# A change to a kernel

A Trainium2 kernel in Tile. Each change is traced through the code before it is run; then its result is given, and at the end why.

## The inputs

From the reference program:

~~~python
D_MODEL = 1024
BATCH = 1
SEQ = 4096
DEPTH = 1
DEC_BATCH = 8
DEC_SEQ = 8
PAST_LEN = 4096
PAGE_SIZE = 128
HEAD_DIM = 64
ATTN_HEADS = D_MODEL // 128
KV_HEADS = max(1, ATTN_HEADS // 4)
Q_PER_KV = ATTN_HEADS // KV_HEADS
ATTN_DIM = ATTN_HEADS * HEAD_DIM
KV_DIM = KV_HEADS * HEAD_DIM
WINDOW = 128
ATTN_BLOCK = WINDOW
MEM_HEADS = 4
MEM_DIM = MEM_HEADS * HEAD_DIM
N_MEM = 256
CONV_DIM = D_MODEL - ATTN_DIM - MEM_DIM
CONV_W = 3
CONV_BUF = CONV_W - 1
MIX_DIM = CONV_DIM + ATTN_DIM + MEM_DIM
IN_DIM = 4 * CONV_DIM + 2 * ATTN_DIM + 2 * KV_DIM + 2 * MEM_DIM
RMS_EPS = 1e-6
kernel_name = "hymba_conv_swa_sink_memxattn_step"
_drawn_inputs = setup_inputs
def setup_inputs(seed: int = 0) -> dict:
    key = jax.random.key(seed)
    ks = jax.random.split(key, 20)
    f32 = jnp.float32
    nrm = lambda k, shp, sc: jax.random.normal(k, shp, f32) * sc
    return {
        "x_prompt": nrm(ks[0], (BATCH, SEQ, D_MODEL), 1.0),
        "x_sample": nrm(ks[1], (DEC_BATCH, DEC_SEQ, D_MODEL), 1.0),
        "mem_prompt": nrm(ks[2], (BATCH, N_MEM, D_MODEL), 1.0),
        "cache_win_k": nrm(ks[3], (DEPTH, DEC_BATCH, WINDOW, KV_HEADS, HEAD_DIM), 1.0),
        "cache_win_v": nrm(ks[4], (DEPTH, DEC_BATCH, WINDOW, KV_HEADS, HEAD_DIM), 1.0),
        "state_conv": nrm(ks[5], (DEPTH, DEC_BATCH, CONV_BUF, CONV_DIM), 1.0),
        "cache_mem_k": nrm(ks[6], (DEPTH, DEC_BATCH, N_MEM, MEM_HEADS, HEAD_DIM), 1.0),
        "cache_mem_v": nrm(ks[7], (DEPTH, DEC_BATCH, N_MEM, MEM_HEADS, HEAD_DIM), 1.0),
        "norm_pre": 1.0 + nrm(ks[8], (DEPTH, D_MODEL), 0.05),
        "norm_post": 1.0 + nrm(ks[9], (DEPTH, D_MODEL), 0.05),
        "norm_mem": 1.0 + nrm(ks[10], (DEPTH, D_MODEL), 0.05),
        "w_in": nrm(ks[11], (DEPTH, D_MODEL, IN_DIM), D_MODEL ** -0.5),
        "conv_w": nrm(ks[12], (DEPTH, CONV_W, CONV_DIM), CONV_W ** -0.5),
        "attn_sinks": nrm(ks[13], (DEPTH, ATTN_HEADS), 0.5),
        "w_mem_kv": nrm(ks[14], (DEPTH, D_MODEL, 2 * MEM_DIM), D_MODEL ** -0.5),
        "w_out": nrm(ks[15], (DEPTH, MIX_DIM, D_MODEL), MIX_DIM ** -0.5),
    }
def setup_inputs(seed=0):
    import zlib
    import numpy as np
    out = dict(_drawn_inputs(seed))
    spreads = {}
    factors = {'attn_sinks': 8.0}
    for name, (base, spread) in spreads.items():
        noise = np.random.default_rng([zlib.crc32(name.encode()), seed]).standard_normal(out[name].shape)
        drawn = base * np.exp(spread * noise) if base else spread * noise
        out[name] = jnp.asarray(drawn.astype(out[name].dtype))
    for name, factor in factors.items():
        out[name] = (out[name] * factor).astype(out[name].dtype)
    return out
~~~

## The kernel

This version passes the check below. Parts that the changes do not touch are left out, as marked.

~~~python
from contextlib import ExitStack
import concourse.bass as bass
import concourse.tile as tile
from concourse import mybir
from concourse.masks import make_identity
from concourse._compat import with_exitstack
F32 = mybir.dt.float32
F32R = mybir.dt.float32r
U8 = mybir.dt.uint8
AF = mybir.ActivationFunctionType
ALU = mybir.AluOpType
AX = mybir.AxisListType
P = 128
D = 1024
KT = D // P
KH = KT // 2
HD = 64
NS = 64
NB = 8
NT = 4096 + NS
HW = 260
NBLK = NT // (2 * HW)
CT = 256
NCH = 4096 // CT
EPS = 1e-6
SCALE = 0.125
NEG = -3.0e38
PRODUCTS = (("A11", "B11"), ("A12", "B21"), ("S2", "T2"), ("S3", "T3"), ("S1", "T1"), ("S4", "B22"), ("A22", "T4"))
NP_ = len(PRODUCTS)
PHASES = (((8, 9), (14, 15), (16, 17), (12, 13)), ((0, 1), (2, 3), (4, 5), (6, 7)), ((10, 11), (18, 19), (20, 21)))
PLAIN_BLOCKS = 2
def f(ap):
    return ap.bitcast(F32)
@with_exitstack
def hybrid_layer(ctx: ExitStack, tc: tile.TileContext, a: dict):
    nc = tc.nc
    TE, V, S, G, DMA = nc.tensor, nc.vector, nc.scalar, nc.gpsimd, nc.sync
    const = ctx.enter_context(tc.tile_pool(name="const", bufs=1))
    tiny = ctx.enter_context(tc.tile_pool(name="tiny", bufs=3))
    gpre = const.tile([P, KT], F32, name="gpre")
    S.dma_start(gpre, a["gpre"])
    ident = const.tile([P, P], F32, name="ident")
    make_identity(nc, ident)
    ones = const.tile([P, P], F32, name="ones")
    G.memset(ones, 1.0)
    mhalf = const.tile([P, 8], F32, name="mhalf")
    G.memset(mhalf, -0.5)
    gmem = const.tile([P, KT], F32, name="gmem")
    convw = const.tile([P, 2, 3], F32, name="convw")
    zs = const.tile([P, 14, NS], F32, name="zs")
    diag = const.tile([P, 2 * HW], F32, name="mix_s")
    mix_s = diag[:, : 8 * NS].rearrange("p (k n) -> p k n", n=NS)
    rowd = [tc.dram_tile([2 * HW], F32, name=f"rowd{b}") for b in range(NBLK)]
    hd = [{o: tc.dram_tile([P, KH, HW], F32, name=f"hd{b}_{o}") for o in ("B12", *(o for _, o in PRODUCTS))}
          for b in range(NBLK)]
# ... lines 56 to 59 left out
    wa = ctx.enter_context(tc.tile_pool(name="wa", bufs=3 * NP_))
    pa = ExitStack()
    wb_stack = ExitStack()
    wb = wb_stack.enter_context(tc.tile_pool(name="wb", bufs=NP_, side="right"))
    psa = ExitStack()
    place = ctx.enter_context(tc.tile_pool(name="place", bufs=1)).tile([P, 2, KH, HW], F32, name="place")
    hxp = pa.enter_context(tc.tile_pool(name="hx", bufs=4))
    hp = pa.enter_context(tc.tile_pool(name="hp", bufs=2))
# ... lines 68 to 70 left out
    def z_pool(where, name, w=2):
        return where.enter_context(tc.tile_pool(name=name, bufs=1))
    def open_phase(ph):
        nonlocal tp, natp, pa2, pa1
        if ph == 0:
            z = [z_pool(kept_z, f"z{n}") for n in range(4)]
            natp = own.enter_context(tc.tile_pool(name="nat", bufs=2))
# ... lines 78 to 82 left out
        else:
            tp = own.enter_context(tc.tile_pool(name="t2", bufs=6))
            z = [z_pool(own, n) for n in ("z8", "z9", "y0", "y1", "z10", "y2")]
            zp[2], zp[1] = [z[0], z[1], z[4]], [z[2], z[3], z[5]]
        if ph < 2:
            tp = own.enter_context(tc.tile_pool(name=f"t{ph}", bufs=(7, 9)[ph]))
        if ph != 1:
            psa.close()
            pa2 = psa.enter_context(tc.tile_pool(name=f"pa{ph}", bufs=2, space=bass.MemoryType.PSUM))
            if ph == 2:
                pa1 = psa.enter_context(tc.tile_pool(name="pa1", bufs=1, space=bass.MemoryType.PSUM))
    tp = natp = pa2 = pa1 = None
    def accumulator(i, w, name):
        if w == 2:
            return pa2.tile([P, 2, 512], F32, tag="xy"[i % 2], name=name, bufs=2 if pa1 is None else 1)
        return pa1.tile([P, 1, 512], F32, tag="xy"[i % 2], name=name)
    def z_tile(w, name):
        pool = zp[w].pop(0)
        used[w].append(pool)
        return pool.tile([P, w, 2, HW], F32, tag="z", name=name)
    def z_done(order):
        for w in zp:
            zp[w] += [used[w][i] for i in order if i < len(used[w])]
            used[w] = []
    late = []
    def flush():
        for fn in late:
            fn()
        late.clear()
    store_queue = [G]
    def store(dst, src):
        if store_queue[0] is G:
            G.dma_start(dst, src)
        else:
            late.append(lambda: DMA.dma_start(dst, src))
    def temp(name):
        return tp.tile([P, 2 * HW if 1 in zp else 2 + 2 * HW], F32, tag="t", name=name)
    def w_slot(qi, name):
        return (wa if qi < 3 else wb).tile([P, 2, 512], F32R, tag="w", name=name)
    def w_raw(pair, o):
        return a["w_in"][pair[int(o[1]) - 1]][:, 512 * (int(o[2]) - 1) : 512 * int(o[2])]
    def w_split(w, raw):
        copy = S.copy(w[:, 0], raw)
        if store_queue[0] is DMA:
            tc.keep_in_program_order(copy)
        V.tensor_tensor(w[:, 1], raw, f(w[:, 0]), op=ALU.subtract)
    def w_load(ph, qi, o, queue=DMA):
        pair = PHASES[ph][qi]
        raw = temp(f"wr{ph}_{qi}{o}")[:, :512]
        queue.dma_start(raw, w_raw(pair, o) if o[0] == "A" else sd[pair][o])
        return raw
# ... lines 134 to 151 left out
    def to_dram(pair):
        sd[pair] = {}
        def keep(o, t):
            sd[pair][o] = tc.dram_tile([P, 512], F32, name=f"sd{pair[0]}{o}")
            store(sd[pair][o], t)
        return keep
    def x_tile(ph, b, o):
        kept = () if ph + b == 0 else ("B11", "B21") if (ph, b) == (0, 1) else ("B12", "B22")
        return place[:, kept.index(o)] if o in kept else hxp.tile([P, KH, HW], F32, tag="hx", name=f"x{ph}_{b}{o}")
    def x_load(ph, b, o, parts=KH):
        kh, g0 = int(o[1]) - 1, (2 * b + int(o[2]) - 1) * HW
        t = x_tile(ph, b, o)
        g = g0
        while g < g0 + HW:
            src, off, n = (a["xt0"], g, 320) if g < 320 else (a["xt"][(g - 320) // 384], (g - 320) % 384, 384)
            w = min(n - off, g0 + HW - g)
            for k in range(0, KH, parts):
                DMA.dma_start(t[:, k : k + parts, g - g0 : g - g0 + w], src[:, KH * kh + k : KH * kh + k + parts, off : off + w])
            g += w
        return t
    RG = 104
    rows = {}
    nat, sq, after_nat = {}, [0], [14]
    row_loads, row_spreads = [], {}
    def rows_load(b, again=False):
        rows[b] = (temp(f"rb{b}")[:, : 2 * HW] if again else natp.tile([P, 2 * HW], F32, tag="rb", name=f"rb{b}"))
        DMA.dma_start(rows[b], rowd[b].partition_broadcast(P))
    def row_load(j):
        if j < 5 * NBLK:
            g = RG * j - NS
            if 2 <= j < 10 or 12 <= j < 14:
                t = (wa if j < 7 or j == 12 else wb).tile([P, 2, 512], F32, tag="w", name=f"nat{j}")
                t = nat[j] = t.rearrange("p a n -> p (a n)")
            else:
                t = nat[j] = natp.tile([P, D], F32, tag="nat", name=f"nat{j}")
# ... lines 187 to 191 left out
    def row_step():
# ... lines 193 to 196 left out
        if i == 0:
            nat["r"] = tiny.tile([P, 8], F32, tag="r", name=f"r{b}", bufs=3)
# ... lines 199 to 204 left out
        if i == 4:
# ... lines 206 to 212 left out
            if b > 0:
                row_spreads[b] = 4
    def rows_diag():
        for i in range(5):
            V.tensor_scalar(diag[:RG, RG * i : RG * (i + 1)], ident[:RG, :RG], nat["factors"][:RG, i : i + 1], None, op0=ALU.mult)
    def rows_product(b):
        acc = pa2.tile([P, 2, 512], F32, tag="y", name=f"rows_y{b}", bufs=2)[:, :, :HW]
        for half in range(2):
            TE.matmul(acc[:, half], ones[:RG], diag[:RG, HW * half : HW * half + HW], start=True, stop=True)
        rows[b] = natp.tile([P, 2 * HW], F32, tag="rb", name=f"rb{b}")
        S.copy(rows[b].rearrange("p (a n) -> p a n", a=2), acc)
    def row_queue():
        for j in row_loads:
            row_load(j)
        row_loads.clear()
        for b in [b for b, n in row_spreads.items() if n == 1]:
            rows_load(b)
        for b in list(row_spreads):
            row_spreads[b] -= 1
            if row_spreads[b] == 0:
                del row_spreads[b]
    def gain_of(o, k):
        kk = KH * (int(o[1]) - 1) + k
        return gpre[:, kk : kk + 1]
    def gain(x, o):
        for k in range(KH):
            S.mul(x[:, k], x[:, k], gain_of(o, k))
    def scale(x, b, o):
        rb = rows[b][:, HW * (int(o[2]) - 1) : HW * int(o[2])]
        V.tensor_tensor(x, x, rb.unsqueeze(1).to_broadcast([P, KH, HW]), op=ALU.mult)
        if b >= PLAIN_BLOCKS or o != "B12":
            store(hd[b][o], x)
    def t_sum(ph, b, o):
        ops = xs[ph, b]
        if o in ("T1", "T2"):
            ops[o] = hxp.tile([P, KH, HW], F32, tag="hx", name=f"x{ph}_{b}{o}")
            x, y = ("B12", "B11") if o == "T1" else ("B22", "T1")
        else:
            x, y = ("B22", "B12") if o == "T3" else ("B21", "T2")
            ops[o] = ops["B12"] if o == "T3" else ops["B21"]
        ins = V.tensor_tensor(ops[o], ops[x], ops[y], op=ALU.subtract)
        if ph == 1:
            if store_queue[0] is DMA:
                tc.keep_in_program_order(ins)
            store(hd[b][o], ops[o])
    def split(src, name):
        hi = hp.tile([P, KH, HW], F32R, tag="hi", name=f"hi{name}")
        lo = hp.tile([P, KH, HW], F32R, tag="lo", name=f"lo{name}")
        S.copy(hi, src)
        V.tensor_tensor(lo, src, f(hi), op=ALU.subtract)
        return hi, lo
    def product(w, h, bank, first=True, last=True):
        i = 0
        for k in range(KH):
            ks = slice(k * P, (k + 1) * P)
            for l, r in ((w[:, 0, ks], h[0][:, k]), (w[:, 0, ks], h[1][:, k]), (w[:, 1, ks], h[0][:, k])):
                TE.matmul(bank[:, :HW], l, r, start=first and i == 0, stop=last and i == 3 * KH - 1)
                i += 1
# ... lines 271 to 289 left out
    def flat(z):
        return z.rearrange("p a n -> p (a n)")
    def tokens(b):
        return slice(2 * HW * b, 2 * HW * (b + 1))
# ... lines 294 to 307 left out
    def finish_v(b, z):
        t = temp(f"v{b}")[:, : 2 * HW]
        S.copy(t, flat(z))
        if b == 0:
            S.copy(zs[:, 5, :], t[:, :NS])
        if b == NBLK - 1:
            store(a["o_vp"], t[:, 2 * HW - P :])
        store(vd[:, tokens(b)], t)
    def finish_gate(b, z, idx, zsi):
        z = flat(z)
        th = temp(f"th{b}_{idx}")[:, : 2 * HW]
        S.activation(th, z, AF.Tanh, scale=0.5)
        V.scalar_tensor_tensor(th, th, 1.0, z, op0=ALU.add, op1=ALU.mult)
        if b == 0:
            V.tensor_copy(zs[:, zsi, :], th[:, :NS])
        store(md[idx, :, tokens(b)], th)
    ub_prev, us_of = [None, None], []
    def us_load():
        for ct in range(2):
            us_of.append(tiny.tile([P, NB, 10], F32, tag="us", name=f"us{ct}", bufs=2))
            DMA.dma_start(us_of[ct][:, :, 0:2], a["convst"][ct])
    def finish_conv_gate(b, ct, zg):
        zg = flat(zg)
        th = temp(f"cth{b}_{ct}")[:, : 2 * HW]
        S.activation(th, zg, AF.Tanh, scale=0.5)
        V.scalar_tensor_tensor(zg, th, 1.0, zg, op0=ALU.add, op1=ALU.mult)
    def finish_conv(b, ct, zc, zh, zg, zb):
# ... lines 335 to 349 left out
        ub_prev[ct] = tiny.tile([P, 2], F32, tag=f"tail{ct}", name=f"tail{b}_{ct}", bufs=2)
# ... lines 351 to 353 left out
        acc = temp(f"cacc{b}_{ct}")[:, :n]
# ... lines 355 to 370 left out
        jobs = []
# ... lines 372 to 394 left out
    def h_load(i):
        if i < len(steps) and steps[i][0] == 2:
            ph, b, p = steps[i]
            o = PRODUCTS[p][1]
            t = hxp.tile([P, KH, HW], F32, tag="hx", name=f"x{ph}_{b}{o}")
            DMA.dma_start(t, hd[b][o])
            xs.setdefault((ph, b), {})[o] = t
    def h_split(i):
        if i < len(steps):
            ph, b, p = steps[i]
            o = PRODUCTS[p][1]
            hs[i] = split(xs[ph, b][o], f"{ph}_{b}{o}")
    def x_of(ph, b, o, parts=KH):
        if ph == 0 or b < PLAIN_BLOCKS:
            t = x_load(ph, b, o, parts)
        else:
            t = x_tile(ph, b, o)
            DMA.dma_start(t, hd[b][o])
        xs.setdefault((ph, b), {})[o] = t
    def x_gain(ph, b, o):
        if ph == 0 or b < PLAIN_BLOCKS:
            gain(xs[ph, b][o], o)
    def x_scale(ph, b, o):
        if ph == 0 or b < PLAIN_BLOCKS:
            scale(xs[ph, b][o], b, o)
    def x_ready(ph, b, o):
        x_gain(ph, b, o)
        x_scale(ph, b, o)
    def next_block(ph, b, p):
        nph, nb = (ph, b + 1) if b + 1 < NBLK else (ph + 1, 0)
        load = lambda o: lambda: x_of(nph, nb, o)
        ready = lambda o: lambda: x_ready(nph, nb, o)
        jobs = []
        if nph < 2:
            jobs += {0: "B11", 3: "B21 B12", 4: "B22"} .get(p, "").split() if ph == 0 else \
                    {0: "B11", 3: "B21", 4: "B12", 5: "B22"}.get(p, "").split()
            jobs = [load(o) for o in jobs]
        if ph == 0:
            jobs.insert(0, row_queue)
            if 1 <= p < 6:
                jobs.append(row_step)
        if p == 1 and nph == 1 and nb < PLAIN_BLOCKS:
            jobs.append(lambda: rows_load(nb, nb > 0))
        if nph < 2:
            jobs += [ready(o) for o in {4: "B11", 5: "B21 B12", 6: "B22"}.get(p, "").split()]
            if p == 6:
                jobs.append(lambda: t_sum(nph, nb, "T1"))
        return jobs
    PLAIN = (("A21", "B11", "x"), ("A11", "B11", "y"), ("A22", "B21", "x"), ("A12", "B21", "y"),
             ("A21", "B12", "x"), ("A11", "B12", "y"), ("A22", "B22", "x"), ("A12", "B22", "y"))
    raw0, zz, pending, h0, kept = {}, {}, {}, {}, {}
    def x_split(b, o, meanwhile=lambda: None):
        x = xs[0, b][o]
        h0[b, o] = hi, lo = [hp.tile([P, KH, HW], F32R, tag=n, name=f"{n}0_{b}{o}") for n in ("hi", "lo")]
        for k in range(KH):
            if k == 1:
                meanwhile()
            g = gain_of(o, k)
            S.mul(hi[:, k], x[:, k], g)
            V.scalar_tensor_tensor(lo[:, k], x[:, k], g, f(hi[:, k]), op0=ALU.mult, op1=ALU.subtract)
    def first_w(o, *qs):
        for q in qs or range(4):
            raw0[q, o] = w_load(0, q, o, S if o == "A21" else DMA)
    def first_fill(o, q, raw=None):
        ws[0, q, o] = w_slot(q, f"w0_{q}{o}")
        w_split(ws[0, q, o], raw0.pop((q, o)) if raw is None else raw)
    def first_sums(q, k):
        def again(o):
            t, w = temp(f"wa{q}{o}")[:, :512], ws[0, q, o]
            V.tensor_tensor(t, f(w[:, 0]), f(w[:, 1]), op=ALU.add)
            return t
# ... lines 466 to 475 left out
            V.tensor_tensor(t12, t12, again("S2") if q == 3 else kept[q, "S2"], op=ALU.subtract)
    def first_fills(q, *os):
        for o in os:
            first_fill(o, q, kept[q, o])
    def z_rows(b, row):
        def one(z):
            z = z.rearrange("p a b n -> p a (b n)")
            V.tensor_tensor(z, z, rows[b].unsqueeze(1).to_broadcast([P, 2, 2 * HW]), op=ALU.mult)
        return [lambda z=zz[b][q][row]: one(z) for q in range(2)]
    def plain_jobs(b, s):
        gains = lambda b, *os: [lambda o=o: x_gain(0, b, o) for o in os]
        scales = lambda b, *os: [lambda o=o: x_scale(0, b, o) for o in os]
        parts = lambda b, o: [lambda: x_split(b, o)]
        fill = lambda o: [lambda q=q: first_fill(o, q) for q in range(4)]
        sums = lambda q, k: [lambda: first_sums(q, k)]
        fills = lambda q, *os: [lambda o=o: first_fills(q, o) for o in os]
        done = lambda b, row: finish(0, b, zz[b], row)
        row = [row_step]
        return {
            (0, 0): lambda: [*fill("A11"), *parts(0, "B21")],
            (0, 1): lambda: fill("A22"),
            (0, 2): lambda: [*fill("A12"), *parts(0, "B12"), *row],
            (0, 3): lambda: [*sums(0, 0), *row, *sums(0, 1), *fills(0, "S2"), *row],
            (0, 4): lambda: [*parts(0, "B22"), *fills(0, "S3", "S1"), *row, *fills(0, "S4"), *row],
            (0, 5): lambda: [*sums(1, 0), *row, *sums(1, 1), *fills(1, "S2", "S3"), *row],
            (0, 6): lambda: [*parts(1, "B11"), *row, *fills(1, "S1", "S4"), *sums(3, 0), *row],
            (0, 7): lambda: [*row, *fills(3, "S2", "S3"), lambda: rows_diag()],
            (1, 0): lambda: [*parts(1, "B21"), *row, *row, lambda: rows_product(0), *z_rows(0, 1)],
            (1, 1): lambda: [*z_rows(0, 0), *done(0, 1), *row, *row],
            (1, 2): lambda: [*parts(1, "B12"), *done(0, 0), *fills(3, "S1"), *row],
            (1, 3): lambda: [*sums(2, 0), *row],
            (1, 4): lambda: [*parts(1, "B22"), lambda: rows_diag(), *gains(2, "B11"), lambda: rows_product(2), *sums(2, 1),
                             *fills(2, "S2"), *row],
            (1, 5): lambda: [*fills(2, "S3", "S1", "S4"), *gains(2, "B21"), *scales(2, "B11"), *row],
            (1, 6): lambda: [*gains(2, "B12"), *scales(2, "B21", "B12"), *row],
            (1, 7): lambda: [lambda: h_split(0), *gains(2, "B22"), *scales(2, "B22"), lambda: t_sum(0, 2, "T1"), *row,
                             *z_rows(1, 1)],
        }[b, s]()
    def plain_loads(b, s):
# ... lines 515 to 519 left out
        if (b, s) == (0, 1):
            first_w("A12")
        for nb, o in {(0, 1): [(0, "B12")], (0, 2): [(0, "B22")], (0, 3): [(1, "B11")], (0, 4): [(1, "B21")],
                      (0, 6): [(1, "B12")], (0, 7): [(1, "B22")], (1, 2): [(2, "B11")], (1, 3): [(2, "B21")],
                      (1, 4): [(2, "B12")], (1, 5): [(2, "B22")]}.get((b, s), ()):
            x_of(0, nb, o)
        row_queue()
# ... lines 527 to 547 left out
    in_order.enter_context(tc.manual_schedule(engines={mybir.EngineType.PE, mybir.EngineType.DVE, mybir.EngineType.SP,
                                                       mybir.EngineType.Activation, mybir.EngineType.Pool}))
    x_of(0, 0, "B11", 2)
    first_w("A21")
    S.mul(tiny.tile([P, 8], F32, tag="mx", name="table"), mhalf, 1.0)
# ... lines 553 to 555 left out
    for _ in range(9):
# ... lines 557 to 567 left out
    pending[0] = [*ends[:2], *z_rows(1, 0), *ends[2:]]
    ends = finish(0, 1, zz[1], 0)
    pending[1], pending[2] = ends[:3], ends[3:]
    pending[3] = [lambda: first_sums(3, 1), lambda: first_fills(3, "S4")]
    right = ctx.enter_context(ExitStack())
    mem_stack = ExitStack()
    mss = const.tile([P, 4], F32, name="mss")
    third = {}
    def third_start():
        keep = right.enter_context(tc.tile_pool(name="memkv", bufs=1, side="right"))
        third["mk"] = keep.tile([P, 2, 4, 256], F32R, name="mk")
        third["mkv"] = keep.tile([P, 2, 512], F32, name="mkv")
        third["vt"] = keep.tile([P, P], F32, name="vt")
        sink, nsink = (keep.tile([P, 8], F32, name=n) for n in ("sink", "nsink"))
        third["sink"], third["nsink"] = sink, nsink
        wmask = third["wmask"] = keep.tile([P, 2, P], U8, name="wmask")
        negs = third["negs"] = keep.tile([P, 2, P], F32, name="negs")
# ... lines 585 to 589 left out
        third["pre"] = right.enter_context(tc.tile_pool(name="pre", bufs=1, side="right"))
        third["mem"] = mem_stack.enter_context(tc.tile_pool(name="mem", bufs=3, side="right"))
        third["ps"] = psa.enter_context(tc.tile_pool(name="psm", bufs=2, space=bass.MemoryType.PSUM))
        tc.keep_in_program_order(DMA.dma_start(gmem, a["gmem"]))
    def mem_load(k):
        xm = third["mem"].tile([P, 256], F32, tag="xm", name=f"xm{k}")
        DMA.dma_start(xm, a["memt"][:, k, :])
        wm = third["mem"].tile([P, 512], F32, tag="wm", name=f"wm{k}")
        DMA.dma_start(wm, a["wmem"][:, k, :])
        third[k] = xm, wm
    def mem_rows(i):
        m, c = divmod(i, 2)
        third["rows", i] = t = temp(f"mnat{i}")[:, :512]
        DMA.dma_start(t, a["mem_n"][m * P : (m + 1) * P, 512 * c : 512 * c + 512])
    def mem_row_sums(i):
        t = third.pop(("rows", i))
        tc.keep_in_program_order(S.activation(t, t, AF.Square, accum_out=mss[:, i : i + 1]))
    def mem_rms():
        V.tensor_tensor(mss[:, 0:4:2], mss[:, 0:4:2], mss[:, 1:4:2], op=ALU.add)
        V.tensor_scalar(mss[:, 0:4:2], mss[:, 0:4:2], 1.0 / D, EPS, op0=ALU.mult, op1=ALU.add)
        G.tensor_tensor(mss[:, 0:4:2], mss[:, 0:4:2], mhalf[:, 0:2], op=ALU.pow)
    def mem_product(k):
        if k == 0:
            third["acc"] = [third["ps"].tile([P, 512], F32, tag="m", name=f"mem_acc{m}") for m in range(2)]
        xm, wm = third.pop(k)
        xs = temp(f"xs{k}")[:, :512].bitcast(F32R).rearrange("p (a n) -> p a n", a=2)
        wh = third["mem"].tile([P, 512], F32R, tag="wh", name=f"wh{k}", bufs=1)
# ... lines 617 to 626 left out
    def mem_out():
        for m in range(2):
            o = third["mkv"][:, m, :]
            V.tensor_scalar(o, third["acc"][m], mss[:, 2 * m : 2 * m + 1], None, op0=ALU.mult)
            store(a["o_memk"][m * P : (m + 1) * P, :], o[:, 0:256])
            store(a["o_memv"][m * P : (m + 1) * P, :], o[:, 256:512])
    def mem_keys():
        mk, mkv = third["mk"], third["mkv"]
        t = third["ps"].tile([P, 512], F32, tag="m", name="mkt").rearrange("p (j m k) -> p j m k", j=2, m=2)
# ... lines 636 to 647 left out
        jobs = []
# ... lines 649 to 669 left out
    def first_chunk():
        mem_stack.close()
        third["work"] = mem_stack.enter_context(tc.tile_pool(name="work", bufs=5, side="right"))
        chunk_load(0)
        chunk = chunks[0]
        chunk.load_mix()
        third["chunk"] = pieces = [lambda: chunk.values(None)]
        for left, right_, both in chunk.pairs():
            pieces += [lambda u=u, n=n: [next(u, None) for _ in range(n)] for n in (2, 1) for u in (left, right_)] + [both]
# ... lines 679 to 681 left out
    raws = {}
    def next_load(nph, q, o, dst=None):
        if dst is None:
            raws[q, o] = w_load(nph, q, o)
        else:
            raws[q, o] = dst
            DMA.dma_start(dst, w_raw(PHASES[nph][q], o) if o[0] == "A" else sd[PHASES[nph][q]][o])
    def next_fill(nph, q, o):
        ws[nph, q, o] = w_slot(q, f"w{nph}_{q}{o}")
        w_split(ws[nph, q, o], raws.pop((q, o)))
    def next_loads(o, rows_place=False):
        jobs = []
        for h in range(2):
            def pair(h=h):
                t = natp.tile([P, D], F32, tag="nat", name=f"wn{h}{o}") if rows_place else None
                for j in range(2):
                    next_load(1, 2 * h + j, o, t[:, 512 * j : 512 * j + 512] if rows_place else None)
            jobs.append(pair)
        return jobs
    def next_fills(o):
        return [lambda q=q: next_fill(1, q, o) for q in range(4)]
    wo, wo_raw = [[None, None] for _ in range(KT)], {}
    def wo_load(j):
        h, k = divmod(j, KT)
        wo_raw[j] = temp(f"wor{j}")[:, :512]
        DMA.dma_start(wo_raw[j], a["w_out"][k][:, 512 * h : 512 * h + 512])
    def wo_split(j):
        h, k = divmod(j, KT)
        wo[k][h] = wa.tile([P, 2, 512], F32R, tag="w", name=f"wo{k}_{h}")
        w_split(wo[k][h], wo_raw.pop(j))
    last = NBLK - 1
    SWITCH = {(0, last - 1, 6): lambda: next_loads("A11", True),
              (0, last, 1): lambda: [*next_fills("A11"), *next_loads("A12"), *next_loads("S2", True)],
              (0, last, 3): lambda: [*next_fills("A12"), *next_fills("S2"), *next_loads("S3")],
              (0, last, 5): lambda: next_fills("S3"),
              (1, 0, 0): lambda: next_loads("S1"),
              (1, 0, 1): lambda: next_loads("S4"),
              (1, 0, 3): lambda: [*next_fills("S1"), *next_loads("A22")],
              (1, 0, 4): lambda: next_fills("S4"),
              (1, 0, 5): lambda: next_fills("A22")}
    def input_projection():
        for i, (ph, b, p) in enumerate(steps):
# ... lines 724 to 742 left out
            jobs = list(pending.pop(i, ()))
            if ph < 2 and p < 3:
                jobs.insert(0, lambda: t_sum(ph, b, f"T{p + 2}"))
            if ph < 2:
                jobs += next_block(ph, b, p)
            if (ph, b, p) == (0, last, 2):
                jobs.append(us_load)
            if ph == 2:
                jobs += third_jobs(b, p)
            if (ph, b) in sums_at and p in (2, 3, 4):
                jobs.append(lambda pair=sums_at[ph, b], k=p - 2: w_sums(pair, k, sums_to[pair]))
            if i > 0 and steps[i - 1][0] == 1 and steps[i - 1][1] == NBLK - 1:
                o = PRODUCTS[steps[i - 1][2]][0]
                for q in range(len(PHASES[2])):
                    jobs.append(lambda q=q, o=o: next_load(2, q, o))
                    pending.setdefault(i + 1, []).append(lambda q=q, o=o: next_fill(2, q, o))
            if ph == 2 and b == last and p > 0:
                for j in ((0, 1, 2), (3, 4, 5), (6, 7, 8), (9, 10), (11, 12, 13), (14, 15))[p - 1]:
                    jobs.append(lambda j=j: wo_load(j))
                    pending.setdefault(i + 1, []).append(lambda j=j: wo_split(j))
# ... lines 763 to 769 left out
            for q in quads:
                w = min(2, len(quads) - q // 2 * 2)
                if q % 2 == 0:
                    if p < 2:
                        zz[b][q // 2][1 - p] = z_tile(w, f"z{ph}_{b}_{q}_{1 - p}")
                    acc = accumulator(i, w, f"c{ph}_{b}_{q}_{p}")
                product(ws[ph, q, PRODUCTS[p][0]], hs[i], acc[:, q % 2])
                if q % 2 == w - 1:
                    evict(p, acc, *zz[b][q // 2])
# ... lines 779 to 784 left out
            if p >= 5:
                ends = finish(ph, b, zz[b], p - 5)
                now = 2 if ph == 0 and b < NBLK - 1 else 1 if ph == 1 and b == 0 else len(ends)
                pending.setdefault(i + 1, []).extend(ends[:now])
                pending.setdefault(i + 2, []).extend(ends[now:])
        for i in sorted(pending):
            for fn in pending[i]:
                fn()
        flush()
    chunks = {}
    def open_attention():
        nonlocal ps, mixp, wp, xp, vp, bp, bq, yp
        own.close()
        mem_stack.close()
        psa.close()
        pa.close()
        ps = {tag: ctx.enter_context(tc.tile_pool(name=f"ps{tag}", bufs=1 if tag == "pv" else 2, space=bass.MemoryType.PSUM))
              for tag in ("z", "t", "pv", "s")}
        vp = ctx.enter_context(tc.tile_pool(name="vp", bufs=5, side="right"))
        yp = ctx.enter_context(tc.tile_pool(name="yp", bufs=2, side="right"))
        bq = att.enter_context(tc.tile_pool(name="bq", bufs=1))
        wp = att.enter_context(tc.tile_pool(name="wp", bufs=2))
        xp = att.enter_context(tc.tile_pool(name="xp", bufs=2))
        bp = att.enter_context(tc.tile_pool(name="bp", bufs=1))
        mixp = att.enter_context(tc.tile_pool(name="mixp", bufs=1))
        late = att.enter_context(tc.tile_pool(name="late", bufs=1))
        third["neg"] = late.tile([P, 4, 192], F32, name="sneg")
        third["scol"] = late.tile([P, 2], F32, name="scol")
        DMA.dma_start(third["neg"], a["smask"])
        DMA.dma_start(third["scol"][:, 0:1], a["sinkcol"])
    ps = mixp = wp = xp = vp = bp = bq = yp = None
    att = ctx.enter_context(ExitStack())
    def psum(tag, name):
        if ps is None:
            return third["ps"].tile([P, 512], F32, tag="m", name=name)
        if tag == "pv":
            return ps[tag].tile([P, 2, 512], F32, tag=tag, name=name)[:, 0]
        return ps[tag].tile([P, 512], F32, tag=tag, name=name)
    def work(pool, shape, tag, name, **kw):
        if ps is None:
            return third["work"].tile(shape, F32, tag="u", name=name)
        return pool.tile(shape, F32, tag=tag, name=name, **kw)
    class Pipe:
        def __init__(self):
            self.waiting, self.due, self.t = [], {}, 0
        def add(self, pair):
            left, right, both = pair
            self.waiting += [(left, None), (right, both)]
        def start(self):
            values, transposes, factors = self.due.pop(self.t, ([], [], []))
            at = lambda n: self.due.setdefault(self.t + n, ([], [], []))
            if self.waiting:
                unit, both = self.waiting.pop(0)
                next(unit)
                at(1)[2].append(unit)
# ... lines 840 to 847 left out
        def drain(self):
            while self.waiting or self.due:
                self.start()
    def both_values(o, left, right):
        n = len(left)
        for i in range(n):
            for half, steps in enumerate((left, right)):
                v, p = steps[i]
                cs = slice(64 * half, 64 * half + 64)
                TE.matmul(o[cs], v[:, cs], p, start=i == 0, stop=i == n - 1, tile_position=(0, 64 * half))
    class Chunk:
        def __init__(self, c):
            self.c = c
            self.t0 = NS + CT * c
            self.ts = slice(self.t0, self.t0 + CT)
        def pool(self, q=False):
            return third["pre"] if self.c == 0 or self.c % 2 else bq if q else bp
        def load_keys(self):
            c, t0 = self.c, self.t0
            self.kst = self.pool().tile([P, 4, P + CT], F32R, tag="k", name=f"kst{c}")
            lo = P if c == 0 else 0
            if c == 0:
                G.memset(f(self.kst[:, :, 0:P]), 0.0)
            for kvh in range(2):
                for half in range(2):
                    G.dma_start(self.kst[half * 64 : half * 64 + 64, 2 * kvh : 2 * kvh + 2, lo:],
                                  qd[:, 0, kvh * 64 : kvh * 64 + 64, t0 - P + lo : t0 + CT].rearrange("a p n -> p a n"))
            self.vT = self.pool().tile([P, CT], F32, tag="vT", name=f"vT{c}")
            DMA.dma_start(self.vT, vd[:, self.ts])
        def load_queries(self):
            self.q = self.pool(True).tile([P, 12, CT], F32R, tag="q", name=f"q{self.c}")
            for part in range(2):
                for hh in range(2):
                    half = hh if part == 0 else 1 - hh
                    G.dma_start(self.q[half * 64 : half * 64 + 64, hh::2, :],
                                  qd[part, 1:7, hh * 64 : hh * 64 + 64, self.ts].rearrange("j p n -> p j n"))
        def load_mix(self):
            if self.c % 3 == 0:
                self.mix = place.rearrange("p a k n -> p (a k n)")[:, : KT * CT].rearrange("p (k n) -> p k n", k=KT)
            else:
                self.mix = (yp if self.c % 3 == 2 else mixp).tile([P, KT, CT], F32, tag="mix", name=f"mix{self.c}", bufs=1)
            DMA.dma_start(self.mix, md[:, :, self.ts].rearrange("k p n -> p k n"))
        def values(self, vt_prev):
            self.vts = [vt_prev]
            for i in range(2):
                t = psum("t", f"vtp{self.c}_{i}")
                TE.transpose(t[:, 0:P], self.vT[:, i * P : i * P + P], ident)
                if self.c == 0:
                    vt = third["vt"] if i else third["work"].tile([P, P], F32, tag="v", name="vt0_0", bufs=1)
                else:
                    vt = vp.tile([P, P], F32, tag="v", name=f"vt{self.c}_{i}")
                S.mul(vt, t[:, 0:P], 0.5)
                self.vts.append(vt)
        def pairs(self):
            w, x = [self.window_pair(i) for i in range(2)], [self.cross_pair(i) for i in range(2)]
            return [w[0], x[0], w[1], x[1]]
        def cross_pair(self, j):
            pts = [[], []]
            def both():
                o = psum("pv", f"xo{self.c}_{j}")[:, :CT]
                both_values(o, *([(third["mkv"][:, kt, 256 + j * P : 256 + (j + 1) * P], pts[hh][kt]) for kt in range(2)]
                                 for hh in range(2)))
                gate = self.mix[:, 2 + j, :]
                V.tensor_tensor(gate, gate, o, op=ALU.mult)
            return *(self.cross_unit(2 * j + hh, pts[hh]) for hh in range(2)), both
        def cross_unit(self, h, pts):
            c, nb = self.c, CT // P
            q = self.q[:, h]
            p = work(xp, [P, nb, 256], "p", f"xp{c}_{h}")
            mx, nm, den, rd = (tiny.tile([P, 4], F32, tag=n, name=f"x{n}{c}_{h}") for n in ("mx", "nm", "den", "rd"))
            s = psum("s", f"xs{c}_{h}").rearrange("p (b k) -> p b k", b=nb)
            for i in range(nb):
                for part in range(2):
# ... lines 921 to 929 left out
            yield 1
            pt = work(xp, [P, 2, CT], "xpt", f"xpt{c}_{h}")
            for kt in range(2):
                t = psum("t", f"xt{c}_{h}_{kt}")
                for i in range(nb):
                    TE.transpose(t[:, i * P : (i + 1) * P], p[:, i, kt * P : (kt + 1) * P], ident)
                (S.copy if kt else V.tensor_copy)(pt[:, kt], t[:, :CT])
                pts.append(pt[:, kt])
        def window_pair(self, i):
            steps = [[], []]
            def both_halves():
                o = ps["pv"].tile([P, 2, 512], F32, tag="pv", name=f"wo{self.c}_{i}")[:, :, :256]
                o = o.rearrange("p a (h q) -> p a h q", h=4)
                for n in range(2):
                    for kvh in range(2):
                        cs = slice(64 * kvh, 64 * kvh + 64)
                        v, p3 = steps[kvh][n]
                        TE.matmul(o[cs, n], v[:, cs], p3[:, :, 64 * n : 64 * n + 64], start=True, stop=False,
                                  tile_position=(0, 64 * kvh))
                for n in range(2):
                    for kvh in range(2):
                        cs, rs = slice(64 * kvh, 64 * kvh + 64), slice(64 - 64 * n, 128 - 64 * n)
                        v, p3 = steps[kvh][n]
                        TE.matmul(o[cs, 1 - n], v[rs, cs], p3[rs, :, 64 - 64 * n : 128 - 64 * n], start=False, stop=True,
                                  tile_position=(64 - 64 * n, 64 * kvh))
                gate = self.mix[:, 4:8, i * P : i * P + P].rearrange("p h (a q) -> p a h q", a=2)
                V.tensor_tensor(gate, gate, o, op=ALU.mult)
            def both():
                o = psum("pv", f"wo{self.c}_{i}")
                both_values(o, *steps)
                gate = self.mix[:, 4:8, i * P : i * P + P]
                V.tensor_tensor(gate, gate, o.rearrange("p (h q) -> p h q", h=4), op=ALU.mult)
            return *(self.window_unit(i, kvh, steps[kvh]) for kvh in range(2)), both if self.c == 0 else both_halves
        def window_unit(self, i, kvh, steps):
# ... lines 964 to 975 left out
            mx = tiny.tile([P, 4], F32, tag="mx", name=f"wmx{b}_{kvh}")
            V.tensor_reduce(mx, sm, axis=AX.X, op=ALU.max)
            nm = tiny.tile([P, 4], F32, tag="nm", name=f"wnm{b}_{kvh}")
            V.scalar_tensor_tensor(nm, mx, -SCALE, third["nsink"][:, 4 * kvh : 4 * kvh + 4], op0=ALU.mult, op1=ALU.min)
            es = tiny.tile([P, 4], F32, tag="es", name=f"wes{b}_{kvh}")
            V.tensor_tensor(es, nm, third["sink"][:, 4 * kvh : 4 * kvh + 4], op=ALU.add)
            S.activation(es, es, AF.Exp)
            den = tiny.tile([P, 4], F32, tag="den", name=f"wden{b}_{kvh}")
# ... lines 984 to 987 left out
            rd = tiny.tile([P, 4], F32, tag="rd", name=f"wrd{b}_{kvh}")
# ... lines 989 to 1006 left out
    def chunk_load(c):
        if c < NCH:
            chunks[c] = Chunk(c)
            chunks[c].load_queries() if c == 2 else chunks[c].load_keys()
            chunks[c].load_keys() if c == 2 else chunks[c].load_queries()
    def transpose_to(dst, srcs, name):
        t = psum("t", name)
        off = 0
        for s_, r in srcs:
            TE.transpose(t[:r, off : off + P], s_, ident)
            off += P
        S.copy(dst, t[: srcs[0][1], :off])
    def sample_mem(bh):
        nb = NB // 2
        big = (bq, third["pre"])[bh].tile([P, 12, CT], F32, tag="q", name=f"sq{bh}")
        km, (p, on, pt) = big[:, 0:8].rearrange("p (a b) n -> p a b n", a=2), (big[:, i] for i in (8, 9, 10))
        qb = big[:, 11].rearrange("p (j b c) -> p j b c", j=2, b=nb)
        vm = (mixp, yp)[bh].tile([P, KT, CT], F32, tag="mix", name=f"svm{bh}", bufs=1).rearrange("p (a b) n -> p a b n", a=2)
# ... lines 1025 to 1040 left out
        mx, nm, den, rd = (tiny.tile([P, 4], F32, tag=n, name=f"sm{n}{bh}") for n in ("mx", "nm", "den", "rd"))
# ... lines 1042 to 1070 left out
    def sample_window():
        keys = bp.tile([P, 4, P + CT], F32, tag="k", name="skc").rearrange("p a n -> p (a n)")
# ... lines 1073 to 1076 left out
        msk = bp.tile([P, 4 * CT], U8, tag="vT", name="smask")[:, : 4 * 192].rearrange("p (a n) -> p a n", a=4)
# ... lines 1078 to 1087 left out
        values = third["pre"].tile([P, 4, P + CT], F32, tag="k", name="svc").rearrange("p a n -> p (a n)")
        vc = values[:, : NB * P].rearrange("p (b k) -> p b k", b=NB)
        DMA.dma_start(vc, a["cwv"])
        vn = vp.tile([P, P], F32, tag="v", name="svn")[:64]
        transpose_to(vn, [(zs[:, 5, :], 64)], "svnt")
        sms = [wp.tile([P, 4, P], F32, tag="sm", name=f"ssm{half}").rearrange("p a n -> p (a n)")[:, : 2 * 192] for half in range(2)]
# ... lines 1094 to 1106 left out
        mx = tiny.tile([P, 4], F32, tag="mx", name="swmx")
# ... lines 1108 to 1110 left out
        nm = tiny.tile([P, 4], F32, tag="nm", name="swnm")
        V.tensor_scalar(nm, mx, -SCALE, scol[:, 1:2], op0=ALU.mult, op1=ALU.min)
        es = tiny.tile([P, 4], F32, tag="es", name="swes")
        S.activation(es, nm, AF.Exp, bias=scol[:, 0:1])
        den = tiny.tile([P, 4], F32, tag="den", name="swden")
# ... lines 1116 to 1118 left out
        rd = tiny.tile([P, 4], F32, tag="rd", name="swrd")
# ... lines 1120 to 1123 left out
        pt = wp.tile([P, 512], F32, tag="pt", name="swpt")
        transpose_to(pt, [(sm[i][:, 0:P], P) for i in range(4)], "swt0")
        ptn = wp.tile([P, 512], F32, tag="pv", name="swptn")[:64]
# ... lines 1127 to 1145 left out
    class Block:
        def __init__(self, b):
            self.b, self.m = b, NS if b == 32 else P
        def load(self):
            b, m = self.b, self.m
            self.xr = yp.tile([P, D], F32, tag="xr", name=f"xr{b}")
            DMA.dma_start(self.xr[:m], a["x_s"] if b == 32 else a["x_p"][b * P : (b + 1) * P, :])
        def split(self):
            parts = lambda n: wa.tile([P, 2, 512], F32R, tag="w", name=n).rearrange("p a (b n) -> p (a b) n", n=P)
            b = self.b
            if b == 32:
                hi = mixp.tile([P, KT, CT], F32R, tag="mix", name="mh_s", bufs=1)[:, :, :P]
                S.copy(hi[:, :, 0:NS], mix_s)
                V.tensor_tensor(hi[:, :, NS:P], mix_s, f(hi[:, :, 0:NS]), op=ALU.subtract)
                self.hl = [hi]
                return
            src = chunks[b // 2].mix[:, :, (b % 2) * P : (b % 2) * P + P]
            hi, lo = parts(f"mh{b}"), parts(f"ml{b}")
            S.copy(hi, src)
            V.tensor_tensor(lo, src, f(hi), op=ALU.subtract)
            self.hl = [hi, lo]
        def run(self, last, start, split, starts):
            b, m = self.b, self.m
            yn = yp.tile([P, D], F32, tag="yn", name=f"yn{b}", bufs=1)
            dst = a["o_ys"] if b == 32 else a["o_yp"][b * P : (b + 1) * P, :]
            st = tiny.tile([P, 4], F32, tag="ms", name=f"yst{b}")
# ... lines 1172 to 1206 left out
    gpost = wa.tile([P, 2, 512], F32, tag="w", name="gpost").rearrange("p a n -> p (a n)")
# ... lines 1208 to 1222 left out
    def run(i, start, starts=(2, 6)):
        def split():
            if i + 1 < len(blocks) and blocks[i + 1].b != 32:
                blocks[i + 1].split()
        if i != 1:
            split()
        if i + 2 < len(blocks):
            blocks[i + 2].load()
        if blocks[i].b == 32:
            blocks[i].split()
        blocks[i].run(i == len(blocks) - 1, start, split if i == 1 else lambda: None, starts)
# ... lines 1234 to 1239 left out
    def late_start():
        start()
        for stage in sample_at.get(quarter[0], ()):
            next(stage, None)
        quarter[0] += 1
# ... lines 1245 to 1247 left out
        for _ in stage:
# ... lines 1249 to 1252 left out
_OUTS = {
# ... lines 1254 to 1257 left out
def _layout(np, i):
    x_p = i["x_prompt"][0]
    x_s = i["x_sample"].reshape(64, 1024)
    def tr(x):
        return x.T.reshape(8, 128, -1).transpose(1, 0, 2)
# ... lines 1263 to 1280 left out
    rows = np.concatenate([cat(256), 768 + cat(256)] + [256 + q for q in pair])
# ... lines 1282 to 1289 left out
    o["sinkcol"] = np.tile(np.repeat(i["attn_sinks"][0], 8), 2).reshape(128, 1)
# ... lines 1291 to 1300 left out
    row = np.arange(128)
# ... lines 1302 to 1309 left out
def kernel(**inputs):
# ... lines 1311 to 1318 left out
    for name, arr in lay.items():
        arrays[f"in_{name}"] = arr
        args[name] = nc.dram_tensor(f"in_{name}", arr.shape, _mybir.dt.from_np(arr.dtype), kind="ExternalInput").ap()
    for name, shape in _OUTS.items():
        args[name] = nc.dram_tensor(name, shape, _mybir.dt.float32, kind="ExternalOutput").ap()
# ... lines 1324 to 1328 left out
    def new_rows(i):
        return kn[:, i].reshape(2, 64, 8, 8).transpose(2, 3, 0, 1)
# ... lines 1331 to 1345 left out
~~~

## The check

Each version is built for the chip and then run in the instruction-level simulator with its race detector on. The run must end, and the outputs must be finite and agree with the reference within bounds. A version can fail by a data race, a semaphore race, a deadlock, NaN or inf, wrong values, a read of memory that it has not written, or a refusal by the build. The simulator fills memory that was never written with NaN and refuses most reads of bytes that still belong to an earlier tile. Tile gives a tile its slot at its first write; tiles of one tag take their slots in the order in which the code first writes them, while other ready work may be reordered; a deadlock over slots is found when the kernel is built.

## Change 1, to the kernel above

~~~diff
--- before.py
+++ after.py
@@ -88,14 +88,18 @@
             tp = own.enter_context(tc.tile_pool(name=f"t{ph}", bufs=(7, 9)[ph]))
         if ph != 1:
             psa.close()
-            pa2 = psa.enter_context(tc.tile_pool(name=f"pa{ph}", bufs=2, space=bass.MemoryType.PSUM))
-            if ph == 2:
-                pa1 = psa.enter_context(tc.tile_pool(name="pa1", bufs=1, space=bass.MemoryType.PSUM))
+            bank = lambda name, bufs: psa.enter_context(tc.tile_pool(name=name, bufs=bufs, space=bass.MemoryType.PSUM))
+            if ph == 0:
+                pa2 = bank("pa0", 2)
+            else:
+                third["ps"] = bank("psm", 2)
+                pa1 = {(tag, w): bank(f"p{tag}{w}", 1) for tag, w in (("y", 2), ("x", 2), ("x", 1), ("y", 1))}
     tp = natp = pa2 = pa1 = None
     def accumulator(i, w, name):
-        if w == 2:
-            return pa2.tile([P, 2, 512], F32, tag="xy"[i % 2], name=name, bufs=2 if pa1 is None else 1)
-        return pa1.tile([P, 1, 512], F32, tag="xy"[i % 2], name=name)
+        tag = "xy"[i % 2]
+        if pa1 is None:
+            return pa2.tile([P, 2, 512], F32, tag=tag, name=name, bufs=2)
+        return pa1[tag, w].tile([P, w, 512], F32, tag="c", name=name)
     def z_tile(w, name):
         pool = zp[w].pop(0)
         used[w].append(pool)
@@ -216,7 +220,7 @@
         for i in range(5):
             V.tensor_scalar(diag[:RG, RG * i : RG * (i + 1)], ident[:RG, :RG], nat["factors"][:RG, i : i + 1], None, op0=ALU.mult)
     def rows_product(b):
-        acc = pa2.tile([P, 2, 512], F32, tag="y", name=f"rows_y{b}", bufs=2)[:, :, :HW]
+        acc = accumulator(1 if b == 0 else 0, 2, f"rows_y{b}")[:, :, :HW]
         for half in range(2):
             TE.matmul(acc[:, half], ones[:RG], diag[:RG, HW * half : HW * half + HW], start=True, stop=True)
         rows[b] = natp.tile([P, 2 * HW], F32, tag="rb", name=f"rb{b}")
@@ -431,12 +435,15 @@
             jobs = [load(o) for o in jobs]
         if ph == 0:
             jobs.insert(0, row_queue)
-            if 1 <= p < 6:
+            if 1 <= p < 4:
                 jobs.append(row_step)
         if p == 1 and nph == 1 and nb < PLAIN_BLOCKS:
             jobs.append(lambda: rows_load(nb, nb > 0))
         if nph < 2:
             jobs += [ready(o) for o in {4: "B11", 5: "B21 B12", 6: "B22"}.get(p, "").split()]
+        if ph == 0 and 4 <= p < 6:
+            jobs.append(row_step)
+        if nph < 2:
             if p == 6:
                 jobs.append(lambda: t_sum(nph, nb, "T1"))
         return jobs
@@ -503,11 +510,11 @@
             (1, 0): lambda: [*parts(1, "B21"), *row, *row, lambda: rows_product(0), *z_rows(0, 1)],
             (1, 1): lambda: [*z_rows(0, 0), *done(0, 1), *row, *row],
             (1, 2): lambda: [*parts(1, "B12"), *done(0, 0), *fills(3, "S1"), *row],
-            (1, 3): lambda: [*sums(2, 0), *row],
-            (1, 4): lambda: [*parts(1, "B22"), lambda: rows_diag(), *gains(2, "B11"), lambda: rows_product(2), *sums(2, 1),
-                             *fills(2, "S2"), *row],
-            (1, 5): lambda: [*fills(2, "S3", "S1", "S4"), *gains(2, "B21"), *scales(2, "B11"), *row],
-            (1, 6): lambda: [*gains(2, "B12"), *scales(2, "B21", "B12"), *row],
+            (1, 3): lambda: sums(2, 0),
+            (1, 4): lambda: [*parts(1, "B22"), *row, *gains(2, "B11"), *sums(2, 1), *fills(2, "S2"), *row],
+            (1, 5): lambda: [*fills(2, "S3", "S1"), lambda: rows_diag(), *gains(2, "B21"), lambda: rows_product(2), *fills(2, "S4"),
+                             *row],
+            (1, 6): lambda: [*scales(2, "B11"), *gains(2, "B12"), *scales(2, "B21", "B12"), *row],
             (1, 7): lambda: [lambda: h_split(0), *gains(2, "B22"), *scales(2, "B22"), lambda: t_sum(0, 2, "T1"), *row,
                              *z_rows(1, 1)],
         }[b, s]()
@@ -589,7 +596,6 @@
         G.memset(negs, NEG)
         third["pre"] = right.enter_context(tc.tile_pool(name="pre", bufs=1, side="right"))
         third["mem"] = mem_stack.enter_context(tc.tile_pool(name="mem", bufs=3, side="right"))
-        third["ps"] = psa.enter_context(tc.tile_pool(name="psm", bufs=2, space=bass.MemoryType.PSUM))
         tc.keep_in_program_order(DMA.dma_start(gmem, a["gmem"]))
     def mem_load(k):
         xm = third["mem"].tile([P, 256], F32, tag="xm", name=f"xm{k}")
@@ -703,7 +709,7 @@
     wo, wo_raw = [[None, None] for _ in range(KT)], {}
     def wo_load(j):
         h, k = divmod(j, KT)
-        wo_raw[j] = temp(f"wor{j}")[:, :512]
+        wo_raw[j] = third["work"].tile([P, 512], F32, tag="u", name=f"wor{j}")
         DMA.dma_start(wo_raw[j], a["w_out"][k][:, 512 * h : 512 * h + 512])
     def wo_split(j):
         h, k = divmod(j, KT)
@@ -756,10 +762,10 @@
                 for q in range(len(PHASES[2])):
                     jobs.append(lambda q=q, o=o: next_load(2, q, o))
                     pending.setdefault(i + 1, []).append(lambda q=q, o=o: next_fill(2, q, o))
-            if ph == 2 and b == last and p > 0:
-                for j in ((0, 1, 2), (3, 4, 5), (6, 7, 8), (9, 10), (11, 12, 13), (14, 15))[p - 1]:
+            if ph == 2 and b == last:
+                for j in ((0, 1, 2), (3, 4), (5, 6, 7), (8, 9), (10, 11, 12), (13, 14, 15), ())[p]:
                     jobs.append(lambda j=j: wo_load(j))
-                    pending.setdefault(i + 1, []).append(lambda j=j: wo_split(j))
+                    pending.setdefault(i + 2, []).append(lambda j=j: wo_split(j))
                 if p == 4:
                     jobs.append(blocks[0].split)
             if (ph, b, p) in SWITCH:
@@ -799,7 +805,7 @@
         psa.close()
         pa.close()
         ps = {tag: ctx.enter_context(tc.tile_pool(name=f"ps{tag}", bufs=1 if tag == "pv" else 2, space=bass.MemoryType.PSUM))
-              for tag in ("z", "t", "pv", "s")}
+              for tag in ("s", "t", "z", "pv")}
         vp = ctx.enter_context(tc.tile_pool(name="vp", bufs=5, side="right"))
         yp = ctx.enter_context(tc.tile_pool(name="yp", bufs=2, side="right"))
         bq = att.enter_context(tc.tile_pool(name="bq", bufs=1))
@@ -899,12 +905,19 @@
                 S.mul(vt, t[:, 0:P], 0.5)
                 self.vts.append(vt)
         def pairs(self):
-            w, x = [self.window_pair(i) for i in range(2)], [self.cross_pair(i) for i in range(2)]
+            w = [self.window_pair(i) for i in range(2)]
+            x = [self.cross_pair(i, [both for _, _, both in w]) for i in range(2)]
+            if self.c:
+                w = [(left, right, lambda: None) for left, right, _ in w]
             return [w[0], x[0], w[1], x[1]]
-        def cross_pair(self, j):
+        def cross_pair(self, j, band_values):
             pts = [[], []]
             def both():
-                o = psum("pv", f"xo{self.c}_{j}")[:, :CT]
+                if self.c:
+                    band_values[j]()
+                    o = self.o[:, 0, CT:]
+                else:
+                    o = psum("pv", f"xo{self.c}_{j}")[:, :CT]
                 both_values(o, *([(third["mkv"][:, kt, 256 + j * P : 256 + (j + 1) * P], pts[hh][kt]) for kt in range(2)]
                                  for hh in range(2)))
                 gate = self.mix[:, 2 + j, :]
@@ -938,8 +951,8 @@
         def window_pair(self, i):
             steps = [[], []]
             def both_halves():
-                o = ps["pv"].tile([P, 2, 512], F32, tag="pv", name=f"wo{self.c}_{i}")[:, :, :256]
-                o = o.rearrange("p a (h q) -> p a h q", h=4)
+                self.o = ps["pv"].tile([P, 2, 512], F32, tag="pv", name=f"wo{self.c}_{i}")
+                o = self.o[:, :, :256].rearrange("p a (h q) -> p a h q", h=4)
                 for n in range(2):
                     for kvh in range(2):
                         cs = slice(64 * kvh, 64 * kvh + 64)
~~~

### Trace

1. Hunks in order.
   - `open_phase`: phase 0 keeps pool `pa0`. Phase 2 opens `third["ps"]` (`psm`) and four one-buffer pools `py2`, `px2`, `px1`, `py1`.
   - `accumulator`: draws from `pa2` while `pa1 is None`, otherwise from `pa1[tag, w]` under tag "c".
   - `rows_product`: its PSUM tile goes through `accumulator`, with tag "y" for b=0 and tag "x" for b=2.
   - `next_block`: at p=4 and p=5 `row_step` moves after `ready`.
   - `plain_jobs`: (1,3) to (1,6) are re-dealt; `rows_diag` and `rows_product(2)` move from (1,4) to (1,5), and `scales(2,"B11")` moves from (1,5) to (1,6).
   - `third_start`: drops its `psm` pool.
   - `wo_load`: uses `third["work"]`, tag "u", instead of `temp`; loads start at p=0 and splits come two steps later.
   - `open_attention`: PSUM pools are opened in another order.
   - `pairs`, `cross_pair`, `window_pair`: for c>0 the cross output shares the window's "pv" tile, at `self.o[:, 0, CT:]`.

2. PSUM size. Phase 0: tags x and y, two buffers each, `[P, 2, 512]` F32 = 2 banks, so 2·2·2 = 8 banks. Phase 2: `psm` 2, then 2+2+1+1, total 8. The former phase-2 layout was 4+2+2 = 8. Attention: s 2, t 2, z 2, pv 2 = 8. All eight banks are taken in each case and none is exceeded.

3. Names in phase 2. Does `third` exist when `open_phase(2)` writes it? `third = {}` runs before `input_projection` is defined, and phase 0 does not touch it. `pa1` is nonlocal. `PHASES[2]` has three entries, so w is 2 for q=0,1 and 1 for q=2; keys ("x",2), ("y",2), ("x",1), ("y",1) all exist. Python resolves every name.

4. Row-step count. Before, (1,3) to (1,7) made 1+1+1+1+1 = 5 calls. After, they make 0+2+1+1+1 = 5. Calls before (1,3): ten in block 0 (1+2+2+2+2+1), then 2+2+1 = 5, so 15. `rows_diag` at (1,4) formerly followed 16 calls; at (1,5) it now follows 17. If calls map one to one onto rows, a new `i == 4` is not reached before call 20, so `nat["factors"]` is not replaced between the two positions. The body of `row_step` is partly left out, but the total by (1,7) is unchanged, so later `row_spreads` timing is too.

5. `next_block`. At p=4, `x_ready` for B11 now precedes `row_step`; `rows_load` is triggered by `row_queue`, which stays first in the list, or, when the next block is in phase 1, by the job at p=1. The row count per block is still p=1,2,3 plus 4,5 = 5. No read moves ahead of its writer: `rows[nb]` is bound by an earlier `row_queue` or, when the next block is in phase 1, by the `rows_load` job at p=1.

6. `scales(2,"B11")` at (1,6) follows `rows_product(2)` at (1,5), which binds `rows[2]`. `gains(2,"B11")` at (1,4) precedes it. `h_split(0)` at (1,7) reads B11 after it. The chain is ordered.

7. Which slots does tag "x" have at (1,5)? `rows_product(2)` calls `accumulator(0, 2, ...)`. With `pa1 is None` that is `pa2.tile([P, 2, 512], tag="x", bufs=2)`. The `PLAIN` list reads, by step:
   - 4: `("A21", "B12", "x")`
   - 5: `("A11", "B12", "y")`
   - 6: `("A22", "B22", "x")`
   - 7: `("A12", "B22", "y")`

   Steps 4 and 6 are the two halves of one output, A21·B12 + A22·B22, and both name "x". Steps 5 and 7 do the same on "y".

8. Is the "x" bank held from step 4 to step 6, or evicted after each step? The body of `plain_block` is left out. The printed `product(w, h, bank, first=True, last=True)` issues `start=first and i == 0, stop=last and i == 3 * KH - 1`. Those two arguments serve only to run one accumulation over two calls in one bank, and the Strassen call `product(ws[ph, q, PRODUCTS[p][0]], hs[i], acc[:, q % 2])` leaves them at their defaults. The explicit x/y column fits accumulators reused two steps later. `z_rows(1, 1)` placed at (1,7) fits an x row finished by step 6.

9. How many tiles is that? `PHASES[0]` has four pairs and each product fills 260 of a bank's 512 columns; two products would need 520, so one bank per quad. Four quads take four banks, which is two `[P, 2, 512]` tiles: both buffers of "x". From step 4 to the eviction at step 6, "x" has no free slot.

10. Old positions under the same count. (1,0) took "y": block 0's y closed at (0,7) and the next y opens at (1,1), so it was free. (1,4) took "y": closed at (1,3), reopened at (1,5), free again. Both old requests fell in a gap of "y".

11. New position. At (1,5) the request is a third "x" tile, named `rows_y2`, first written by `TE.matmul(acc[:, half], ones[:RG], diag[...], start=True, stop=True)`. Its slot needs the release of an "x" tile, which needs that tile's eviction after step 6, which needs step 6's matmuls. `tc.manual_schedule` lists `EngineType.PE`, so PE keeps the written order, and the rows matmul of (1,5) stands ahead of step 6's matmuls, whether jobs run before or after step 5's own products. PE waits at the rows matmul for a release that only later PE work can cause. This is a cycle over slots. Reordering on other engines cannot break it, since the cycle closes through PE order and its other edges are slot and data edges.

12. Could the cycle be avoided by an eviction after step 4? Only if `plain_block` adds partial sums outside PSUM; the `first`/`last` arguments speak against that. This is the one unseen link.

13. `wo_load` on "u". Five buffers are shared with the units of the first chunk. The split of p=0's three loads is pending for p=2, and `jobs = list(pending.pop(i, ()))` puts it ahead of p=2's loads. Splits past the end run in `for i in sorted(pending)`. Where `third["work"]` is opened relative to p=0 lies in `third_jobs`, left out.

14. Shared "pv" tile. Band values occupy columns 0 to 255 of both banks, cross values 256 to 511 of bank 0. The PSUM page of the Trainium skill says a `first_mm` clears the bits of its bank and written quadrants but not the data. The band group is stopped before `both_values` starts, so nothing still accumulating loses its bits. `self.o` is bound by `band_values[j]()` on the line before its read. The window's `p3` tiles live longer; the `Pipe` lines that fix that distance are left out.

15. Weighing. The met-first fault is the third "x" tile at (1,5), with both slots held by the open sums of steps 4 and 6 and PE in program order. It does not depend on timing and would be found while the slots are assigned. The "u" and `p3` lifetimes are lesser risks and come later. The forecast is a slot deadlock at build, with the unseen eviction in `plain_block` as the remaining doubt.

Verdict before the run: it deadlocks (chance of passing: 22 in 100).

### Result

The version deadlocked.

~~~text
DeadlockException: Deadlock detected!
Tile nat19_1343 (needed by I-1344, InstDMACopy from kernel.py::195) is waiting for a slot of tag 'nat' of pool 'nat' (bufs=2); all of that tag's slots are held by nat17_1265, nat18_1267.
Tile rows_y2_1322 (needed by I-1323, InstMatmult from kernel.py::225) is waiting for a slot of tag 'x' of pool 'pa0' (bufs=2); all of that tag's slots are held by c0_1_0_4_1190, c0_1_2_4_1231.
If the tiles on a line above must be live at the same time, raise bufs= for their tag or give some of them another tag.
  line 1337, in kernel: with _tile.TileContext(nc) as tc:
~~~

## Trying a fix

Steps 7 to 11 found it. `rows_y2` is the third tile on tag 'x' of pool `pa0`; its two buffers hold `c0_1_0_4` and `c0_1_2_4`, open until (1, 6). `nat19` behind `nat17` and `nat18` likely only follows. The product needs a closed tag: "y" at (1, 4).

~~~diff
--- before.py
+++ after.py
@@ -221,5 +221,5 @@
             V.tensor_scalar(diag[:RG, RG * i : RG * (i + 1)], ident[:RG, :RG], nat["factors"][:RG, i : i + 1], None, op0=ALU.mult)
     def rows_product(b):
-        acc = accumulator(1 if b == 0 else 0, 2, f"rows_y{b}")[:, :, :HW]
+        acc = accumulator(1, 2, f"rows_y{b}")[:, :, :HW]
         for half in range(2):
             TE.matmul(acc[:, half], ones[:RG], diag[:RG, HW * half : HW * half + HW], start=True, stop=True)
@@ -512,7 +512,7 @@
             (1, 2): lambda: [*parts(1, "B12"), *done(0, 0), *fills(3, "S1"), *row],
             (1, 3): lambda: sums(2, 0),
-            (1, 4): lambda: [*parts(1, "B22"), *row, *gains(2, "B11"), *sums(2, 1), *fills(2, "S2"), *row],
-            (1, 5): lambda: [*fills(2, "S3", "S1"), lambda: rows_diag(), *gains(2, "B21"), lambda: rows_product(2), *fills(2, "S4"),
-                             *row],
+            (1, 4): lambda: [*parts(1, "B22"), *row, lambda: rows_diag(), *gains(2, "B11"), lambda: rows_product(2), *sums(2, 1),
+                             *fills(2, "S2"), *row],
+            (1, 5): lambda: [*fills(2, "S3", "S1"), *gains(2, "B21"), *fills(2, "S4"), *row],
             (1, 6): lambda: [*scales(2, "B11"), *gains(2, "B12"), *scales(2, "B21", "B12"), *row],
             (1, 7): lambda: [lambda: h_split(0), *gains(2, "B22"), *scales(2, "B22"), lambda: t_sum(0, 2, "T1"), *row,
~~~

At (1, 4) the "y" sums of steps 1 and 3 are closed and those of step 5 not yet open, so `rows_y2` gets a slot without waiting for later PE work. `rows_diag` again follows sixteen `row_step` calls, as in the passing kernel. The PSUM total stays at eight banks. What remains is what the deadlock may hide: the five "u" buffers shared by `wo_load`, and window tiles held until the cross pair ends. The forecast is a pass. Chance of passing: 72 in 100.

The patched version passed the check.

The pass confirms that a "y" slot of `pa0` can be had at (1, 4) and that `nat` and "u" do not then deadlock in this build; the version was not run on a chip. The patch cures the fault and gives up the move of `rows_diag` and `rows_product(2)` to (1, 5) and the tag "x" for b=2; the other hunks stay. That the "y" sums are closed at (1, 4) rests partly on the left-out body of `plain_block`.

## Why change 1 failed

The message names the waiting tile and the two that hold its slots; the program order of PE comes from `tc.manual_schedule`. The rule: a tile waits while all slots of its tag are held, and when the releases depend on later work of an engine kept in program order behind that tile's first write, the wait never ends. Before the change these lines were protected by tag "y" at (1,4), in the gap between the y sums of steps 1 and 3 and those of steps 5 and 7.

On a chip. The build stops while the instructions are being ordered, so no program exists and nothing reaches a chip.

The trace in hindsight. Steps 7 to 11 decided it and hold. The counts of step 4 hold too: 10 calls in block 0, 15 before (1,3), and `rows_diag` moved from after 16 calls to after 17; the patched version returns it to 16.

Step 8 rested on the left-out `plain_block`; the tiles of step 4 that the message shows as held settle that doubt and the one in step 12. The `nat` line was not forecast, and it was gone once the rows product had its slot.

The lesser risks of steps 13 and 14, the slots of `third["work"]` and the `p3` lifetimes, stand unchanged in the patched version, which passed, so they did no harm in its run.

To carry over. When a job that takes a PSUM tile moves to another step of an in-order PE schedule, check that its tag has at that step a slot that is free or whose release needs no later PE work. An accumulator held open across that step is neither.
